# A change to a kernel

A Trainium2 kernel in raw Bass. Each change is traced through the code before it is run; then its result is given, and at the end why.

## The inputs

From the reference program:

~~~python
D_MODEL = 1024
BATCH = 1
SEQ = 256
DEPTH = 2
N_A_LAYERS = DEPTH // 2
N_B_LAYERS = DEPTH - N_A_LAYERS
CONV_WIDTH = 3
D_FF = ((8 * D_MODEL // 3 + 127) // 128) * 128
HEAD_DIM = 128
N_HEADS = D_MODEL // HEAD_DIM
BLOCK_SIZE = 256
TOP_K_BLOCKS = 3
Q_CHUNK = 128
EPS = 1e-6
kernel_name = "yoco_shortconv_moba_convffn"
_drawn_inputs = setup_inputs
def setup_inputs(seed: int = 0) -> dict:
    key = jax.random.key(seed)
    ks = jax.random.split(key, 16)
    D, F = D_MODEL, D_FF
    def nrm(k, shape, fan_in):
        return jax.random.normal(k, shape, jnp.float32) * (fan_in ** -0.5)
    def gain(k, shape):
        return 1.0 + 0.05 * jax.random.normal(k, shape, jnp.float32)
    return {
        "x": jax.random.normal(ks[0], (BATCH, SEQ, D), jnp.float32),
        "norm_mix": gain(ks[1], (DEPTH, D)),
        "norm_ffn": gain(ks[2], (DEPTH, D)),
        "ffn_w_up": nrm(ks[3], (DEPTH, D, 2 * F), D),
        "ffn_conv": nrm(ks[4], (DEPTH, CONV_WIDTH, F), CONV_WIDTH),
        "ffn_conv_b": 0.01 * jax.random.normal(ks[5], (DEPTH, F), jnp.float32),
        "ffn_w_down": nrm(ks[6], (DEPTH, F, D), F),
        "a_w_in": nrm(ks[7], (N_A_LAYERS, D, 3 * D), D),
        "a_conv": nrm(ks[8], (N_A_LAYERS, CONV_WIDTH, D), CONV_WIDTH),
        "a_w_out": nrm(ks[9], (N_A_LAYERS, D, D), D),
        "kv_norm": gain(ks[10], (D,)),
        "w_kv": nrm(ks[11], (D, 2 * D), D),
        "b_w_q": nrm(ks[12], (N_B_LAYERS, D, D), D),
        "b_w_o": nrm(ks[13], (N_B_LAYERS, D, D), D),
        "final_norm": gain(ks[14], (D,)),
    }
def setup_inputs(seed=0):
    import zlib
    import numpy as np
    out = dict(_drawn_inputs(seed))
    spreads = {}
    factors = {'ffn_conv_b': 8.0, 'kv_norm': 3.929}
    for name, (base, spread) in spreads.items():
        noise = np.random.default_rng([zlib.crc32(name.encode()), seed]).standard_normal(out[name].shape)
        drawn = base * np.exp(spread * noise) if base else spread * noise
        out[name] = __import__('jax').numpy.asarray(drawn.astype(out[name].dtype))
    for name, factor in factors.items():
        out[name] = (out[name] * factor).astype(out[name].dtype)
    return out
~~~

## The kernel

This version passes the check below. Parts that the changes do not touch are left out, as marked.

~~~python
from contextlib import ExitStack
import concourse.bass as bass
from concourse import mybir
F32 = mybir.dt.float32
F32R = mybir.dt.float32r
ALU = mybir.AluOpType
ACT = mybir.ActivationFunctionType
AX_X = mybir.AxisListType.X
P = 128
EPS = 1e-6
# ... lines 11 to 23 stand in the diff
    SCALE = float(P) ** -0.5
    SLOPE = [2.0 ** (-8.0 * (h + 1) / NH) for h in range(NH)]
    assert S == 2 * P and D == 1024 and UNITS * 2 * P == F and COLS == 2 * D and UNITS % 4 == 3
    A_IN, A_B, A_OUT = 0, KD, KD + KD // 2
    FFN = [A_OUT + KD // 2, 0]
    V0 = FFN[0] + 3 * UNITS
    KQ0 = V0 + KD // 2
# ... lines 31 to 36 stand in the diff
    assert TURN % RAW == 0 and TURN % SPLIT == 0
    AHEAD = [FFN[0] + 1, V0 + 1, FFN[1] + 1]
# ... lines 39 to 61 left out
    assert place(V0 - 2) == place(V0 + 2) == place(V0 + 6) and place(V0 - 1) == place(V0 + 3) == place(V0 + 5)
    def gate_slot(l, j):
# ... lines 64 to 75 stand in the diff
        def sb(name, shape, dt=F32):
            return ctx.enter_context(nc.sbuf_tensor(name, shape, dt))
        def sem(name):
            return ctx.enter_context(nc.semaphore(name))
        raw = sb("raw", [P, RAW, COLS])
        wgt = sb("wgt", [P, 2, SPLIT + 1, COLS], F32R)
        xs = sb("xs", [P, 2, D])
        hA = sb("hA", [P, 2, KD, S], F32R)
# ... lines 84 to 86 left out
        v_lo = sb("v_lo", [P, 2, D], F32R)
        kq_hi = sb("kq_hi", [P, 2, 2, 512], F32R)
# ... lines 89 to 103 stand in the diff
        tail_ms = sb("tail_ms", [P, 1])
        rstd = sb("rstd", [P, 2])
        minus_half = sb("minus_half", [P, 1])
        mx = sb("mx", [P, 2, 2])
        nbias = sb("nbias", [P, 2, 2])
# ... lines 109 to 118 stand in the diff
        whole = scratch[:, 1024:2048].rearrange("p (b e n) -> p b e n", b=2, e=2)
        a_whole = gain[:].rearrange("p (b e n) -> p b e n", b=2, e=2)
        act_hi = kq_hi[:].rearrange("p a b n -> p (a b n)").rearrange("p (u e n) -> p u e n", u=4, e=2)
        act_lo = kq_lo[:].rearrange("p a b n -> p (a b n)").rearrange("p (u e n) -> p u e n", u=4, e=2)
        pair = [ctx.enter_context(nc.psum_tensor(f"pair{i}", [P, 2, 512], F32)) for i in range(2)]
        acc = [[ctx.enter_context(nc.psum_tensor(f"acc{t}{h}", [P, 512], F32)) for h in range(2)] for t in range(2)]
        by_rows = [pair[t][:, 0, :] for t in range(2)]
        tr = [pair[h][:, 1, :] for h in range(2)]
# ... lines 127 to 137 stand in the diff
        w_lo_ready = sem("w_lo_ready")
        ahead_hi = sem("ahead_hi")
        ahead_lo = sem("ahead_lo")
# ... lines 141 to 150 stand in the diff
        c_scaled = sem("c_scaled")
        x_new = sem("x_new")
        squared = sem("squared")
# ... lines 154 to 156 left out
        normed_ready = sem("normed_ready")
        x_T = sem("x_T")
        kv_scaled = sem("kv_scaled")
        late_normed = sem("late_normed")
        opening_copied = sem("opening_copied")
# ... lines 162 to 172 stand in the diff
        a_sum = sem("a_sum")
        cx_ready = sem("cx_ready")
# ... lines 175 to 210 left out
        tail_scaled = sem("tail_scaled")
# ... lines 212 to 230 stand in the diff
            return 2 * (l * (UNITS - 1) + j - 1) + b + 1
        def head_bank(h):
            return pair[0][:, h % 2, :] if h >= NH - 2 else acc[h // 2 % 2][h % 2][:]
# ... lines 234 to 309 stand in the diff
                sp.wait_ge(tail_scaled, h + 1)
                sp.dma_start(out_rows[:, 1, cols], normed[:, 1, cols]).then_inc(stored, 16)
            sp.wait_ge(stored, 80)
        @block.gpsimd
        def _(pool):
# ... lines 315 to 317 left out
            pool.memset(ident[:], 0.0).then_inc(zeroed, 1)
            pool.memset(minus_half[:], -0.5).then_inc(zeroed, 1)
            pool.wait_ge(zeroed, 2)
            pool.affine_select(out=ident[:], in_=ident[:], compare_op=ALU.not_equal, fill=1.0, base=0,
                               pattern=[[-1, P]], channel_multiplier=1).then_inc(consts, 1)
            pool.wait_ge(first_hi, 1)
            early = [w[:, 0:COLS // 4] for w in split_slot(0)]
            pool.tensor_tensor(early[1], raw[:, 0, 0:COLS // 4], early[0].bitcast(F32), ALU.subtract).then_inc(early_lo, 1)
            for t in range(2):
                root(0, t)
            pool.wait_ge(inv_all_ready, 1)
            for i in range(KD // 2):
                pool.wait_ge(a_sum, a_turn(i, 0))
# ... lines 331 to 346 left out
        def _(act):
            def hi(s, turn=None):
                act.wait_ge(landed[s % RAW], after(16 * (s // RAW + 1), turn, 16 * (TURN // RAW)))
                if s >= SPLIT:
                    act.wait_ge(slot_done, after(before(s) + 1, turn, TURN))
                act.activation(split_slot(s)[0], raw[:, s % RAW, :], ACT.Copy).then_inc(w_hi_ready, 2 if s + 1 in AHEAD else 1)
            def hi_ahead(o):
# ... lines 354 to 357 left out
                act.activation(split_slot(s)[0], raw[:, s % RAW, :], ACT.Copy).then_inc(ahead_hi, 1)
            def square(z, t, h):
                part = xs[:, t, 512 * h:512 * h + 512]
                if z:
# ... lines 362 to 388 stand in the diff
            def boundary(r, n):
# ... lines 390 to 471 left out
            def exp(h):
                e = h % 2
                act.wait_ge(nbias_ready, h + 1)
                for t, cols in ((0, slice(0, 128)), (1, slice(128, 384))):
                    act.activation(logits[:, e, cols], logits[:, e, cols], ACT.Exp, bias=nbias[:, e, t:t + 1],
                                   scale=SCALE, accum_out=psums[:, e, t:t + 1]).then_inc(exp_ready, 1)
            def kq_copy(i):
                act.wait_ge(slot_done, KQ0 + i + 1)
# ... lines 480 to 486 stand in the diff
                act.activation(kq_hi[:, i // 2 % 2, i % 2, :].rearrange("p (e n) -> p e n", e=2), whole[:, i % 2],
                               ACT.Copy).then_inc(kq_hi_ready, 1)
# ... lines 489 to 494 left out
            def first_quarter_hi(q):
                act.wait_ge(*((first_landed[q], 16) if q < 3 else (landed[0], 16)))
                part = slice(q * COLS // 4, (q + 1) * COLS // 4)
                act.activation(split_slot(0)[0][:, part], raw[:, 0, part],
                               ACT.Copy).then_inc(first_hi if q < 3 else w_hi_ready, 1)
            def second_half_hi(g):
                act.wait_ge(*((landed[1], 16) if g else (second_landed, 16)))
# ... lines 502 to 540 stand in the diff
                hi(2 * i + 3)
                mixer_cross(i, 1)
# ... lines 543 to 554 left out
            load_gain(1)
# ... lines 556 to 561 stand in the diff
            v(0, 0)
            hi(V0 + 3)
# ... lines 564 to 630 left out
        def _(dve):
            def lo(s, turn=None):
                dve.wait_ge(w_hi_ready, after(s + 1, turn, TURN))
                whi, wlo = split_slot(s)
                dve.tensor_tensor(wlo, raw[:, s % RAW, :], whi.bitcast(F32),
                                  ALU.subtract).then_inc(w_lo_ready, 2 if s + 1 in AHEAD else 1)
# ... lines 637 to 642 left out
            def lo_ahead(o):
                dve.wait_ge(ahead_hi, o + 1)
                whi, wlo = split_slot(AHEAD[o])
                dve.tensor_tensor(wlo, raw[:, AHEAD[o] % RAW, :], whi.bitcast(F32), ALU.subtract).then_inc(ahead_lo, 1)
            def residual(r, t, h):
                dve.wait_ge(*((slot_done, LAST[r] + 1) if t and h else (acc_done, 3 * r + 2 * t + h + 1)))
                part = xs[:, t, 512 * h:512 * h + 512]
                if r:
                    dve.tensor_tensor(part, part, acc[t][h][:], ALU.add).then_inc(x_new, 1)
                else:
                    dve.wait_ge(rstd_ready, t + 1)
# ... lines 654 to 662 stand in the diff
            def apply_gain(n, t, h):
                dve.wait_ge(gain_in, 16 * (GAINED.index(n) + 1))
                dve.wait_ge(x_new, step4(STAT[n] - 1, t, h))
                cols = slice(512 * h, 512 * h + 512)
                dve.tensor_tensor(normed[:, t, cols], xs[:, t, cols], gain[:, cols], ALU.mult).then_inc(gained, 1)
            def normalise(n, t):
                dve.wait_ge(rstd_ready, 2 * STAT[n] + t + 1)
                for h in range(2):
                    cols = slice(512 * h, 512 * h + 512)
                    if n == 2:
                        dve.wait_ge(x_new, step4(1, t, h))
                        dve.tensor_scalar(normed[:, t, cols], xs[:, t, cols], rstd[:, t:t + 1], None,
                                          ALU.mult).then_inc(normed_ready, 1)
                    else:
                        dve.wait_ge(gained, step4(GAINED.index(n), t, h))
                        dve.tensor_scalar(normed[:, t, cols], normed[:, t, cols], rstd[:, t:t + 1], None,
# ... lines 679 to 694 stand in the diff
                                      ALU.subtract).then_inc(h_lo_ready, 1)
# ... lines 696 to 779 left out
            def a_whole_sum(i, b):
                dve.wait_ge(a_cross, a_turn(i, b))
                dve.tensor_tensor(a_whole[:, b], a_whole[:, b], main[b], ALU.add).then_inc(a_sum, 1)
            c_all, cx = a_whole[:, 0], a_whole[:, 1]
            def conv_a(i):
                dve.wait_ge(a_sum, a_turn(i, 1))
                dve.wait_ge(c_scaled, i + 1)
                dve.tensor_tensor(cx, c_all, cx, ALU.mult).then_inc(cx_ready, 1)
# ... lines 788 to 794 stand in the diff
                                             in1=conv_out[:, f, 1:S], op0=ALU.mult, op1=ALU.add).then_inc(a_conv_op, 1)
                    dve.wait_ge(a_conv_op, 2 * f + 2)
                    dve.scalar_tensor_tensor(out=conv_out[:, f, 2:S], in0=cx[:, e, 0:S - 2], scalar=tap[0],
                                             in1=conv_out[:, f, 2:S], op0=ALU.mult, op1=ALU.add).then_inc(a_conv_done, 1)
# ... lines 799 to 831 left out
            def normal_probs(h):
# ... lines 833 to 835 left out
                dve.wait_ge(rinv_ready, h + 1)
# ... lines 837 to 852 stand in the diff
                dve.tensor_tensor(wlo, raw[:, 0, q * COLS // 4:(q + 1) * COLS // 4], whi.bitcast(F32),
                                  ALU.subtract).then_inc(first_lo if q < 3 else w_lo_ready, 1)
            def second_half_lo(g):
                dve.wait_ge(*((w_hi_ready, 2) if g else (second_hi, 1)))
# ... lines 857 to 892 stand in the diff
                lo(2 * i + 3)
                a_whole_sum(i, 1)
# ... lines 895 to 1003 left out
        def _(pe):
# ... lines 1005 to 1009 left out
            def wait_slot(s, turn=None):
                if s in AHEAD:
                    pe.wait_ge(ahead_lo, AHEAD.index(s) + 1)
                    return
                pe.wait_ge(w_lo_ready, after(s + 1, turn, TURN))
            def project(s, b, hid, halves):
# ... lines 1016 to 1027 left out
                    return last
                for turn_of, run in enumerate((narrow, both) if b else (both, narrow)):
# ... lines 1030 to 1041 stand in the diff
                    for k in ks:
                        w = slice(256 * k + P * e, 256 * k + P * e + P)
                        pe.matmul(pair[b][:, e, :].rearrange("p (a n) -> p a n", a=2), whi[:, w], hA[:, :, k, :],
                                  start=k == 0, stop=False)
            def part_narrow(s, b, ks):
                wlo = split_slot(s)[1]
                for e in range(2):
                    for k in ks:
                        w = slice(256 * k + P * e, 256 * k + P * e + P)
                        last = pe.matmul(pair[b][:, e, 0:S], wlo[:, w], hA[:, 0, k, :], start=False, stop=k == KD - 1)
                return last
            def rows_of_two(s, t, n=None, late=None):
# ... lines 1054 to 1056 left out
                for g in range(2):
                    for k in range(4 * g, 4 * g + 4):
                        w = slice(256 * k, 256 * k + 256)
# ... lines 1060 to 1072 stand in the diff
                ah, al = [part[:, P * t:P * t + P] for part in left[e]]
                wh, wl = [[w[:, D * e + 512 * h:D * e + 512 * h + 512] for h in range(2)] for w in split_slot(s)]
# ... lines 1075 to 1078 left out
                for h in range(2):
                    last = pe.matmul(acc[t][h][:], al, wh[h], start=False, stop=h == closes)
# ... lines 1081 to 1089 stand in the diff
                    last.then_inc(x_T, 1)
            def accumulate_half(s, left, t, h, closes=True):
                whi, wlo = split_slot(s)
# ... lines 1093 to 1177 left out
            def ffn(l, n):
                open_two(FFN[l], n)
                two_after_opening(gate_slot(l, 1), l)
                gate_up(l, 2)
                pe.wait_ge(squared, step4(2 * l + 1, 1, 1))
                down(l, 2)
                for j in range(3, UNITS):
                    gate_up(l, j)
                    down(l, j)
                j = UNITS - 2
                U = l * UNITS + j
                ends = (FFN[l] + 3 * UNITS - 2, act_pair(j), (act_lo_ready, U + 1), act_pair(j + 1), (act_lo_ready, U + 2))
                if l:
# ... lines 1191 to 1244 stand in the diff
            for k in range(KD // 2):
                pe.wait_ge(a_sum, a_turn(KD // 2 - 1 + k // 2, k % 2))
# ... lines 1247 to 1259 left out
            rows_of_two(V0 + 2, 1).then_inc(slot_done, 2)
            wait_slot(KQ0)
# ... lines 1262 to 1268 stand in the diff
                dst = head_bank(h)
# ... lines 1270 to 1322 left out
            out_rows_of(1, 0).then_inc(slot_done, 1)
            weigh(2 * p)
# ... lines 1325 to 1342 stand in the diff
~~~

## The check

Each version is built for the chip and then run in the instruction-level simulator with its race detector on. The run must end, and the outputs must be finite and agree with the reference within bounds. A version can fail by a data race, a semaphore race, a deadlock, NaN or inf, wrong values, a read of memory that it has not written, or a refusal by the build. The simulator fills memory that was never written with NaN and refuses most reads of bytes that still belong to an earlier tile. The race detector takes semaphore waits and drains, with what follows from them, as order. Queue order serves between TensorE's matmuls and transposes, except in the row-tile case below; on another engine it does not order a compute instruction's write after an earlier compute instruction's read, whatever the distance. It also counts as data races, when nothing orders them, two engines on one PSUM bank and 32-partition quadrant, reads included; two matmuls from different row tiles of one tiling mode into one bank and quadrant; and two Pool instructions in which different Q7 cores both read or both write the same 16 partitions, the cores being counted from each operand's start partition. A wait on an engine's compute instruction covers its earlier compute instructions. Most reads of SBUF or PSUM bytes last written under another tensor's name are refused, padding included.

## Change 1, to the kernel above

~~~diff
--- before.py
+++ after.py
@@ -11,13 +11,30 @@
 RAW = 6
 SPLIT = 3
 MASKED = -1e30
-def build(nc, x, norm_mix, norm_ffn, ffn_w_up, ffn_conv, ffn_conv_b, ffn_w_down,
-          a_w_in, a_conv, a_w_out, kv_norm, w_kv, b_w_q, b_w_o, final_norm, out):
+def slot_order(D, F):
+    units = F // 256
+    order = []
+    for i in range(D // 256):
+        order += [("a_w_in", 0, D + 256 * i, False), ("a_w_in", 0, 2 * D + 256 * i, False)]
+    order += [("a_w_in", 0, 256 * i, False) for i in range(D // 256)]
+    order += [("a_w_out", 0, 256 * i, True) for i in range(D // 256)]
+    def ffn(l):
+        pieces = []
+        for j in range(units):
+            pieces += [("ffn_w_up", l, 256 * j, False), ("ffn_w_up", l, F + 256 * j, False)]
+            if j >= 2:
+                pieces.append(("ffn_w_down", l, 256 * (j - 2), True))
+        return pieces + [("ffn_w_down", l, 256 * j, True) for j in (units - 2, units - 1)]
+    order += ffn(0)
+    order += [("w_kv", None, D + 256 * i, False) for i in (0, 1, 3, 2)]
+    for i in range(D // 256):
+        order += [("w_kv", None, 256 * i, False), ("b_w_q", 0, 256 * i, False)]
+    order += [("b_w_o", 0, 256 * i, True) for i in range(D // 256)]
+    return order + ffn(1)
+def build(nc, x, start_x, weights, params, norm_ffn, final_norm, out, F, TAPS):
     _, S, D = x.shape
-    F = ffn_conv.shape[2]
     KD = D // P
     NH = D // P
-    TAPS = ffn_conv.shape[1]
     UNITS = F // (2 * P)
     FT = F // P
     COLS = KD * 256
@@ -31,6 +48,7 @@
     O0 = KQ0 + KD
     FFN[1] = O0 + KD // 2
     SLOTS = FFN[1] + 3 * UNITS
+    assert tuple(weights.shape) == (SLOTS, P, COLS)
     LOOPED = 4
     TURN = 3 * LOOPED
     TURNS = (UNITS - 3) // LOOPED
@@ -64,12 +82,6 @@
         return FFN[l] + (2 * j if j < 2 else 3 * j - 2)
     def after(n, turn, step):
         return n if turn is None else n + step * turn
-    def rows(w):
-        return w.rearrange("(k p) n -> p k n", p=P)
-    in_rows, aout_rows = rows(a_w_in[0]), rows(a_w_out[0])
-    kv_rows, q_rows, o_rows = rows(w_kv), rows(b_w_q[0]), rows(b_w_o[0])
-    up_rows = [rows(ffn_w_up[l]) for l in range(2)]
-    down_rows = [rows(ffn_w_down[l]) for l in range(2)]
     x_rows = x[0].rearrange("(t p) n -> p t n", p=P)
     out_rows = out[0].rearrange("(t p) n -> p t n", p=P)
     with ExitStack() as ctx:
@@ -89,15 +101,13 @@
         kq_lo = sb("kq_lo", [P, 2, 2, 512], F32R)
         pt_hi = sb("pt_hi", [P, 2, 384], F32R)
         pt_lo = sb("pt_lo", [P, 2, 384], F32R)
-        scratch = sb("scratch", [P, 2 * D])
+        staged = sb("staged", [P, KD + 2 * D])
         gain = sb("gain", [P, D])
         dist = sb("dist", [P, 384])
         ident = sb("ident", [P, P])
-        par_rows = sb("par_rows", [P, 3, P])
-        a_par = sb("a_par", [P, (TAPS + 1) * KD])
-        g_par = sb("g_par", [P, KD])
+        warm_tile = sb("warm_tile", [P, P])
+        par = sb("par", [P, TAPS * KD + 2 * ((TAPS + 1) * FT + KD)])
         inv_ms = sb("inv_ms", [P, 2])
-        f_par = sb("f_par", [P, 2, (TAPS + 1) * FT + KD])
         sumsq = sb("sumsq", [P, 2, 2])
         msq = sb("msq", [P, 2, 2])
         tail_sq = sb("tail_sq", [P, 1])
@@ -109,10 +119,14 @@
         psums = sb("psums", [P, 2, 2])
         rinv = sb("rinv", [P, 2, 2])
         hB = wgt[:, :, SPARE, :].rearrange("p a (k n) -> p a k n", k=KD)
-        normed = scratch[:].rearrange("p (t n) -> p t n", t=2)
+        g_par = staged[:, 0:KD]
+        scratch = staged[:, KD:KD + 2 * D]
+        x_T0 = scratch.rearrange("p (k n) -> p k n", k=KD)
+        a_par = par[:, 0:TAPS * KD]
+        f_par = par[:, TAPS * KD:].rearrange("p (l n) -> p l n", l=2)
+        normed = scratch.rearrange("p (t n) -> p t n", t=2)
         inv_all = dist[:, 0:S]
-        x_scaled = scratch[:].rearrange("p (h t k n) -> p h t k n", h=2, t=2, k=4)
-        conv_out = scratch[:].rearrange("p (f n) -> p f n", f=KD)
+        conv_out = scratch.rearrange("p (f n) -> p f n", f=KD)
         glu = scratch[:, 0:1024].rearrange("p (b e n) -> p b e n", b=2, e=2)
         logits = scratch[:, 0:768].rearrange("p (e n) -> p e n", e=2)
         opening = scratch[:, 1024:2048].rearrange("p (t n) -> p t n", t=2)
@@ -127,11 +141,12 @@
         main = [pair[b][:, :, 0:256] for b in range(2)]
         cross = [pair[b][:, :, 256:512] for b in range(2)]
         landed = [sem(f"landed{r}") for r in range(RAW)]
-        x_in = [[sem(f"x_in_{t}{h}") for h in range(2)] for t in range(2)]
+        x_in = [sem(f"x_in_{t}") for t in range(2)]
+        x_T_in = [sem(f"x_T_in{q}") for q in range(4)]
         gain_in = sem("gain_in")
         gained = sem("gained")
-        g_par_in = sem("g_par_in")
         par_in = sem("par_in")
+        warmed = sem("warmed")
         consts = sem("consts")
         zeroed = sem("zeroed")
         w_hi_ready = sem("w_hi_ready")
@@ -141,10 +156,6 @@
         slot_done = sem("slot_done")
         rows_done = sem("rows_done")
         acc_done = sem("acc_done")
-        g_par_T = sem("g_par_T")
-        g_par_ready = sem("g_par_ready")
-        par_T = sem("par_T")
-        par_ready = sem("par_ready")
         inv_ready = sem("inv_ready")
         inv_T = sem("inv_T")
         inv_all_ready = sem("inv_all_ready")
@@ -162,11 +173,16 @@
         opening_T = sem("opening_T")
         first_landed = [sem(f"first_landed{q}") for q in range(3)]
         second_landed = sem("second_landed")
+        third_landed = sem("third_landed")
+        start_hi_ready = sem("start_hi_ready")
+        start_lo_ready = sem("start_lo_ready")
         first_hi = sem("first_hi")
         early_lo = sem("early_lo")
         first_lo = sem("first_lo")
         second_hi = sem("second_hi")
         second_lo = sem("second_lo")
+        third_hi = sem("third_hi")
+        third_lo = sem("third_lo")
         h_hi_ready = sem("h_hi_ready")
         h_lo_ready = sem("h_lo_ready")
         a_cross = sem("a_cross")
@@ -212,19 +228,18 @@
         def split_slot(s):
             return wgt[:, 0, place(s), :], wgt[:, 1, place(s), :]
         STAT = [0, 1, 2, 2, 3, 4]
-        GAIN = [norm_mix[0], norm_ffn[0], kv_norm, norm_mix[1], norm_ffn[1], final_norm]
+        GAIN = {1: norm_ffn[0], 4: norm_ffn[1], 5: final_norm}
         HID = [hA, hA, hA, hB, hA]
         LAST = [A_OUT + KD // 2 - 1, FFN[0] + 3 * UNITS - 1, O0 + KD // 2 - 1, FFN[1] + 3 * UNITS - 1]
         GAINED = [1, 4, 5]
+        def hidden(n, t, h):
+            return step4(n - 1, t, h)
         def turned(n, t, h):
-            return step4(n if n < 3 else n - 1, t, h)
+            return hidden(n if n < 3 else n - 1, t, h)
         def by_feature(t, h):
             return normed[:, t, 512 * h:512 * h + 512].rearrange("p (k n) -> p k n", k=4)
         def step4(n, t, h):
             return 4 * n + 2 * t + h + 1
-        def start_step(t, h):
-            return 2 * h + t + 1
-        BY_HALF = [(t, h) for h in range(2) for t in range(2)]
         def a_turn(i, b):
             return 2 * i + b + 1
         def f_turn(l, j, b):
@@ -234,76 +249,37 @@
         block = ctx.enter_context(nc.Block())
         @block.sync
         def _(sp):
-            def load(s, src, turn=None):
+            def load(s):
                 if s >= RAW:
-                    sp.wait_ge(w_lo_ready, after(s - RAW + 1, turn, TURN))
+                    sp.wait_ge(w_lo_ready, s - RAW + 1)
                 if s == RAW:
                     sp.wait_ge(early_lo, 1)
-                sp.dma_start(raw[:, s % RAW, :].rearrange("p (k n) -> p k n", k=src.shape[1]), src).then_inc(landed[s % RAW], 16)
-            def wide(w, c0):
-                return w[:, :, bass.ds(c0, 256)]
-            def ffn_loads(l, j, turn=None):
-                s, at = gate_slot(l, j), after(j, turn, LOOPED)
-                load(s, wide(up_rows[l], at * 256), turn)
-                load(s + 1, wide(up_rows[l], at * 256 + F), turn)
-                if j >= 2:
-                    load(s + 2, down_rows[l][:, bass.ds(at * 2 - 4, 2), :], turn)
-            def ffn_stream(l):
-                for j in range(3):
-                    ffn_loads(l, j)
-                with sp.Fori(0, TURNS) as turn:
-                    for j in range(3, 3 + LOOPED):
-                        ffn_loads(l, j, turn)
-                for i in range(2):
-                    j = UNITS - 2 + i
-                    load(FFN[l] + 3 * UNITS - 2 + i, down_rows[l][:, 2 * j:2 * j + 2, :])
-            def x_block(t, h):
-                sp.dma_start(xs[:, t, 512 * h:512 * h + 512], x_rows[:, t, 512 * h:512 * h + 512]).then_inc(x_in[t][h], 16)
+                sp.dma_start(raw[:, s % RAW, :], weights[s]).then_inc(landed[s % RAW], 16)
+            def load_half(s, g, landing):
+                part = slice(g * COLS // 2, (g + 1) * COLS // 2)
+                sp.dma_start(raw[:, s, part], weights[s, :, part]).then_inc(landing, 16)
+            def x_columns(q):
+                part = slice(KD + 512 * q if q else 0, KD + 512 * (q + 1))
+                sp.dma_start(staged[:, part], start_x[:, part]).then_inc(x_T_in[q], 16)
             def first_quarter(q):
-                part = raw[:, 0, :].rearrange("p (q k n) -> p q k n", q=4, n=256)[:, q]
-                sp.dma_start(part, in_rows[:, 2 * q:2 * q + 2, D:D + 256]).then_inc(first_landed[q] if q < 3 else landed[0], 16)
-            x_block(0, 0)
-            x_block(1, 0)
-            first_quarter(0)
-            x_block(0, 1)
-            first_quarter(1)
-            x_block(1, 1)
-            first_quarter(2)
-            first_quarter(3)
-            halves = raw[:, 1, :].rearrange("p (g k n) -> p g k n", g=2, n=256)
-            for g, landing in enumerate((second_landed, landed[1])):
-                sp.dma_start(halves[:, g], in_rows[:, 4 * g:4 * g + 4, 2 * D:2 * D + 256]).then_inc(landing, 16)
-                if g == 0:
-                    sp.dma_start(par_rows[KD:(TAPS + 1) * KD, 0, :],
-                                 a_conv[0].rearrange("t (k n) -> (t k) n", n=P)).then_inc(par_in, 16)
-                    for l in range(2):
-                        sp.dma_start(par_rows[0:TAPS * FT, 1 + l, :],
-                                     ffn_conv[l].rearrange("t (k n) -> (t k) n", n=P)).then_inc(par_in, 16)
-                        sp.dma_start(par_rows[TAPS * FT:(TAPS + 1) * FT, 1 + l, :],
-                                     ffn_conv_b[l].rearrange("(k n) -> k n", n=P)).then_inc(par_in, 16)
-                    for l, weight in enumerate((kv_norm, norm_mix[1])):
-                        sp.dma_start(par_rows[(TAPS + 1) * FT:(TAPS + 1) * FT + KD, 1 + l, :],
-                                     weight.rearrange("(k n) -> k n", n=P)).then_inc(par_in, 16)
-            load(2, wide(in_rows, D + 256))
-            load(3, wide(in_rows, 2 * D + 256))
-            for i in range(2, KD // 2):
-                load(A_IN + 2 * i, wide(in_rows, D + 256 * i))
-                load(A_IN + 2 * i + 1, wide(in_rows, 2 * D + 256 * i))
-            for i in range(KD // 2):
-                load(A_B + i, wide(in_rows, 256 * i))
-            for i in range(KD // 2):
-                load(A_OUT + i, aout_rows[:, 2 * i:2 * i + 2, :])
-            ffn_stream(0)
-            for i in range(KD // 2):
-                load(V0 + i, wide(kv_rows, D + 256 * (0, 1, 3, 2)[i]))
-            for i in range(KD // 2):
-                load(KQ0 + 2 * i, wide(kv_rows, 256 * i))
-                load(KQ0 + 2 * i + 1, wide(q_rows, 256 * i))
-            for i in range(KD // 2):
-                load(O0 + i, o_rows[:, 2 * i:2 * i + 2, :])
-            ffn_stream(1)
+                part = slice(q * COLS // 4, (q + 1) * COLS // 4)
+                sp.dma_start(raw[:, 0, part], weights[0, :, part]).then_inc(first_landed[q] if q < 3 else landed[0], 16)
+            def x_tile(t):
+                sp.dma_start(xs[:, t, :], x_rows[:, t, :]).then_inc(x_in[t], 16)
+            for q in range(4):
+                x_columns(q)
+                first_quarter(q)
+            load_half(1, 0, second_landed)
+            load_half(1, 1, landed[1])
+            x_tile(0)
+            load_half(2, 0, third_landed)
+            x_tile(1)
+            load_half(2, 1, landed[2])
+            sp.dma_start(par[:], params).then_inc(par_in, 16)
+            for s in range(3, SLOTS):
+                load(s)
             for h in range(2):
-                sp.wait_ge(normed_ready, step4(5, 0, h))
+                sp.wait_ge(normed_ready, hidden(5, 0, h))
                 sp.dma_start(out_rows[:, 0, 512 * h:512 * h + 512],
                              normed[:, 0, 512 * h:512 * h + 512]).then_inc(stored, 16)
             for h, cols in enumerate((slice(0, 512), slice(768, 1024))):
@@ -362,27 +338,24 @@
                     act.wait_ge(x_new, step4(z - 1, t, h))
                     spare = acc[t][h][:]
                 else:
-                    act.wait_ge(x_in[t][h], 16)
-                    if t or h:
-                        act.wait_ge(squared, start_step(t, h) - 1)
-                    spare = gain[:, 0:512]
+                    act.wait_ge(x_in[t], 16)
+                    spare = acc[t][h][:]
                 act.activation(spare, part, ACT.Square, accum_out=sumsq[:, t, h:h + 1]).then_inc(squared, 1)
-            def start_hi(t, h):
-                act.wait_ge(normed_ready, start_step(t, h))
-                act.activation(hA[:, 0, 4 * h:4 * h + 4, P * t:P * t + P], x_scaled[:, h, t],
-                               ACT.Copy).then_inc(h_hi_ready, 1)
+            def start_hi(k):
+                act.wait_ge(x_T_in[k // 2], 16)
+                act.activation(hA[:, 0, k, :], x_T0[:, k, :], ACT.Copy, scale=g_par[:, k:k + 1]).then_inc(start_hi_ready, 1)
             def h_hi(n, t, h):
                 if n == 2:
                     act.wait_ge(kv_scaled, 2 * t + h + 1)
                 elif n == 3:
-                    act.wait_ge(normed_ready, step4(3, t, h))
+                    act.wait_ge(normed_ready, hidden(3, t, h))
                 else:
                     act.wait_ge(x_T, turned(n, t, h))
                 part = by_feature(t, h) if n in (2, 3) else tr[h].rearrange("p (k n) -> p k n", k=4)
                 act.activation(HID[n][:, 0, 4 * h:4 * h + 4, P * t:P * t + P], part, ACT.Copy).then_inc(h_hi_ready, 1)
             def load_gain(n):
                 if n > 1:
-                    act.wait_ge(normed_ready, step4(GAINED[GAINED.index(n) - 1], 1, 1))
+                    act.wait_ge(normed_ready, hidden(GAINED[GAINED.index(n) - 1], 1, 1))
                 else:
                     act.wait_ge(gated, KD // 2)
                 act.dma_start(gain[:], GAIN[n].rearrange("(a n) -> a n", a=1).to_broadcast([P, D])).then_inc(gain_in, 16)
@@ -480,7 +453,7 @@
                 if i >= 2:
                     act.wait_ge(kq_lo_ready, i - 1)
                 else:
-                    act.wait_ge(h_lo_ready, step4(3, 1, i))
+                    act.wait_ge(h_lo_ready, hidden(3, 1, i))
                 act.activation(whole[:, i % 2], cross[i % 2], ACT.Copy).then_inc(kq_cross, 1)
             def kq(i):
                 act.wait_ge(kq_sum, i + 1)
@@ -502,39 +475,41 @@
                 part = slice(g * COLS // 2, (g + 1) * COLS // 2)
                 act.activation(split_slot(1)[0][:, part], raw[:, 1, part],
                                ACT.Copy).then_inc(w_hi_ready if g else second_hi, 1)
-            act.dma_start(par_rows[0:KD, 0, :], norm_mix[0].rearrange("(k n) -> k n", n=P)).then_inc(g_par_in, 16)
+            def third_half_hi(g):
+                act.wait_ge(*((landed[2], 16) if g else (third_landed, 16)))
+                part = slice(g * COLS // 2, (g + 1) * COLS // 2)
+                act.activation(split_slot(2)[0][:, part], raw[:, 2, part],
+                               ACT.Copy).then_inc(w_hi_ready if g else third_hi, 1)
+            for k in range(4):
+                start_hi(k)
+            for q in (1, 2, 3):
+                first_quarter_hi(q)
+                if q < 3:
+                    start_hi(2 * q + 2)
+                    start_hi(2 * q + 3)
+            second_half_hi(0)
+            second_half_hi(1)
             square(0, 0, 0)
-            start_hi(0, 0)
-            start_hi(1, 0)
-            first_quarter_hi(0)
-            first_quarter_hi(1)
-            start_hi(0, 1)
-            start_hi(1, 1)
-            first_quarter_hi(2)
-            first_quarter_hi(3)
-            second_half_hi(0)
-            square(0, 1, 0)
-            second_half_hi(1)
             square(0, 0, 1)
-            square(0, 1, 1)
             def mixer_cross(i, b):
                 if i < KD // 2:
                     act.wait_ge(slot_done, A_IN + 2 * i + b + 1)
                     if i:
                         act.wait_ge(*((a_conv_done, 2 * i) if b else (cx_ready, i)))
-                    elif b == 0:
-                        act.wait_ge(squared, 4)
                 else:
                     act.wait_ge(slot_done, A_B + 2 * (i - KD // 2) + b + 1)
                     k = 2 * (i - KD // 2) + b
                     act.wait_ge(*((gated, k - 1) if k >= 2 else (a_conv_done, KD) if k else (cx_ready, KD // 2)))
                 act.activation(a_whole[:, b], cross[b], ACT.Copy).then_inc(a_cross, 1)
             mixer_cross(0, 0)
-            hi(2)
+            third_half_hi(0)
+            square(0, 1, 0)
+            square(0, 1, 1)
+            mixer_cross(0, 1)
+            third_half_hi(1)
             act.wait_ge(inv_T, 1)
             act.activation(inv_all, acc[0][0][:, 0:S], ACT.Copy).then_inc(inv_all_ready, 1)
             hi(3)
-            mixer_cross(0, 1)
             hi(4)
             for i in range(1, KD // 2):
                 mixer_cross(i, 0)
@@ -556,6 +531,7 @@
             hi(A_OUT + 2)
             hi(A_OUT + 3)
             hi(A_OUT + 4)
+            act.wait_ge(par_in, 16)
             boundary(0, 1)
             ffn(0)
             shared_boundary()
@@ -654,9 +630,9 @@
                     dve.scalar_tensor_tensor(out=part, in0=acc[t][h][:], scalar=rstd[:, t:t + 1], in1=part,
                                              op0=ALU.mult, op1=ALU.add).then_inc(x_new, 1)
             def mean_square(z, t):
-                dve.wait_ge(squared, step4(z, t, 0) if z else start_step(t, 0))
+                dve.wait_ge(squared, step4(z, t, 0))
                 dve.tensor_scalar(msq[:, t, 0:1], sumsq[:, t, 0:1], 1.0 / D, EPS, ALU.mult, ALU.add).then_inc(ms_part, 1)
-                dve.wait_ge(squared, step4(z, t, 1) if z else start_step(t, 1))
+                dve.wait_ge(squared, step4(z, t, 1))
                 dve.wait_ge(ms_part, 2 * z + t + 1)
                 dve.tensor_scalar(msq[:, t, 1:2], sumsq[:, t, 1:2], 1.0 / D, msq[:, t, 0:1],
                                   ALU.mult, ALU.add).then_inc(ms_full, 1)
@@ -679,16 +655,16 @@
                                           ALU.mult).then_inc(normed_ready, 1)
             def feature_scale(n, t):
                 for h in range(2):
-                    dve.wait_ge(x_T, step4(2, t, h))
+                    dve.wait_ge(x_T, hidden(2, t, h))
                     if n == 3:
-                        dve.wait_ge(h_lo_ready, step4(2, t, h))
+                        dve.wait_ge(h_lo_ready, hidden(2, t, h))
                     at = (TAPS + 1) * FT + 4 * h
                     weights = f_par[:, n - 2, at:at + 4].unsqueeze(2).to_broadcast([P, 4, P])
                     dve.tensor_tensor(by_feature(t, h), acc[t][h][:].rearrange("p (k n) -> p k n", k=4), weights,
                                       ALU.mult).then_inc(kv_scaled if n == 2 else normed_ready, 1)
             def h_lo(n, t):
                 for h in range(2):
-                    dve.wait_ge(h_hi_ready, step4(n, t, h))
+                    dve.wait_ge(h_hi_ready, hidden(n, t, h))
                     dve.tensor_tensor(HID[n][:, 1, 4 * h:4 * h + 4, P * t:P * t + P],
                                       by_feature(t, h) if n in (2, 3) else tr[h].rearrange("p (k n) -> p k n", k=4),
                                       HID[n][:, 0, 4 * h:4 * h + 4, P * t:P * t + P].bitcast(F32),
@@ -788,7 +764,7 @@
                 dve.wait_ge(cx_ready, i + 1)
                 for e in range(2):
                     f = 2 * i + e
-                    tap = [a_par[:, (c + 1) * KD + f:(c + 1) * KD + f + 1] for c in range(TAPS)]
+                    tap = [a_par[:, c * KD + f:c * KD + f + 1] for c in range(TAPS)]
                     dve.tensor_scalar(conv_out[:, f, :], cx[:, e, :], tap[2], None, ALU.mult).then_inc(a_conv_op, 1)
                     dve.wait_ge(a_conv_op, 2 * f + 1)
                     dve.scalar_tensor_tensor(out=conv_out[:, f, 1:S], in0=cx[:, e, 0:S - 1], scalar=tap[1],
@@ -837,16 +813,14 @@
                 for t, cols in ((0, slice(0, 128)), (1, slice(128, 384))):
                     dve.tensor_scalar(logits[:, e, cols], logits[:, e, cols], rinv[:, e, t:t + 1], None,
                                       ALU.mult).then_inc(probs_ready, 1)
-            def scaled(t, h):
-                dve.wait_ge(x_T, start_step(t, h))
-                weights = g_par[:, 4 * h:4 * h + 4].unsqueeze(2).to_broadcast([P, 4, P])
-                dve.tensor_tensor(x_scaled[:, h, t], acc[t][h][:].rearrange("p (k n) -> p k n", k=4), weights,
-                                  ALU.mult).then_inc(normed_ready, 1)
-            def start_lo(t, h):
-                dve.wait_ge(h_hi_ready, start_step(t, h))
-                cols = slice(P * t, P * t + P)
-                dve.tensor_tensor(hA[:, 1, 4 * h:4 * h + 4, cols], x_scaled[:, h, t],
-                                  hA[:, 0, 4 * h:4 * h + 4, cols].bitcast(F32), ALU.subtract).then_inc(h_lo_ready, 1)
+            def start_lo(k):
+                dve.wait_ge(start_hi_ready, k + 1)
+                dve.scalar_tensor_tensor(out=hA[:, 1, k, :], in0=x_T0[:, k, :], scalar=g_par[:, k:k + 1],
+                                         in1=hA[:, 0, k, :].bitcast(F32), op0=ALU.mult,
+                                         op1=ALU.subtract).then_inc(start_lo_ready, 1)
+            def start_weights():
+                dve.wait_ge(first_landed[0], 16)
+                dve.tensor_copy(split_slot(0)[0][:, 0:COLS // 4], raw[:, 0, 0:COLS // 4]).then_inc(first_hi, 1)
             def first_quarter_lo(q):
                 dve.wait_ge(*((first_hi, q + 1) if q < 3 else (w_hi_ready, 1)))
                 whi, wlo = [w[:, q * COLS // 4:(q + 1) * COLS // 4] for w in split_slot(0)]
@@ -857,36 +831,34 @@
                 whi, wlo = [w[:, g * COLS // 2:(g + 1) * COLS // 2] for w in split_slot(1)]
                 dve.tensor_tensor(wlo, raw[:, 1, g * COLS // 2:(g + 1) * COLS // 2], whi.bitcast(F32),
                                   ALU.subtract).then_inc(w_lo_ready if g else second_lo, 1)
-            dve.wait_ge(g_par_T, 1)
-            dve.tensor_copy(g_par[:], pair[1][:, 0, 0:KD]).then_inc(g_par_ready, 1)
-            dve.wait_ge(g_par_ready, 1)
-            scaled(0, 0)
-            scaled(1, 0)
-            start_lo(0, 0)
-            start_lo(1, 0)
-            scaled(0, 1)
-            first_quarter_lo(1)
-            scaled(1, 1)
-            start_lo(0, 1)
-            start_lo(1, 1)
-            for q in range(2, 4):
+            def third_half_lo(g):
+                dve.wait_ge(*((w_hi_ready, 3) if g else (third_hi, 1)))
+                whi, wlo = [w[:, g * COLS // 2:(g + 1) * COLS // 2] for w in split_slot(2)]
+                dve.tensor_tensor(wlo, raw[:, 2, g * COLS // 2:(g + 1) * COLS // 2], whi.bitcast(F32),
+                                  ALU.subtract).then_inc(w_lo_ready if g else third_lo, 1)
+            dve.memset(warm_tile[:], 1.0).then_inc(warmed, 1)
+            start_lo(0)
+            start_weights()
+            for k in range(1, 4):
+                start_lo(k)
+            for q in range(1, 4):
                 first_quarter_lo(q)
+                if q < 3:
+                    start_lo(2 * q + 2)
+                    start_lo(2 * q + 3)
             second_half_lo(0)
+            a_whole_sum(0, 0)
+            second_half_lo(1)
             mean_square(0, 0)
+            third_half_lo(0)
             mean_square(0, 1)
             dve.wait_ge(ms_full, 2)
             dve.reciprocal(inv_ms[:], msq[:, :, 1]).then_inc(inv_ready, 1)
-            second_half_lo(1)
-            a_whole_sum(0, 0)
-            lo(2)
-            dve.wait_ge(par_T, 1)
-            dve.tensor_copy(a_par[:], acc[0][1][:, 0:(TAPS + 1) * KD]).then_inc(par_ready, 1)
-            for l in range(2):
-                dve.tensor_copy(f_par[:, l, :], acc[1][l][:, 0:(TAPS + 1) * FT + KD]).then_inc(par_ready, 1)
-            dve.wait_ge(par_ready, 3)
+            a_whole_sum(0, 1)
+            third_half_lo(1)
+            dve.wait_ge(par_in, 16)
+            conv_a(0)
             lo(3)
-            a_whole_sum(0, 1)
-            conv_a(0)
             lo(4)
             for i in range(1, KD // 2):
                 a_whole_sum(i, 0)
@@ -1030,12 +1002,6 @@
                     for e in halves:
                         last = run(e, turn_of == 0)
                 return last
-            def start_transposes(t, h):
-                pe.wait_ge(x_in[t][h], 16)
-                for k in range(4):
-                    last = pe.transpose(acc[t][h][:, P * k:P * k + P],
-                                        xs[:, t, 512 * h + P * k:512 * h + P * k + P], ident[:])
-                last.then_inc(x_T, 1)
             def part_both(s, b, ks):
                 whi = split_slot(s)[0]
                 for e in range(2):
@@ -1060,13 +1026,13 @@
                         if late and k == KD - 1:
                             late()
                         if n is not None and k % 4 == 0:
-                            pe.wait_ge(h_hi_ready, step4(n, t, g))
+                            pe.wait_ge(h_hi_ready, hidden(n, t, g))
                         for part in range(2):
                             pe.matmul(dst, hA[:, 0, k, tok], wgt[:, part, a:b + 1:b - a, w], start=k == 0 and part == 0, stop=False)
                     for k in range(4 * g, 4 * g + 4):
                         w = slice(256 * k, 256 * k + 256)
                         if n is not None and k % 4 == 0:
-                            pe.wait_ge(h_lo_ready, step4(n, t, g))
+                            pe.wait_ge(h_lo_ready, hidden(n, t, g))
                         last = pe.matmul(dst, hA[:, 1, k, tok], wgt[:, 0, a:b + 1:b - a, w], start=False, stop=k == KD - 1)
                 return last
             def accumulate(s, left, t, e, first=False, closes=None):
@@ -1081,9 +1047,9 @@
                 return last
             def transposes(n, t):
                 for h in range(2):
-                    pe.wait_ge(*((late_normed, 1) if (n, t, h) == (2, 1, 1) else (normed_ready, step4(n, t, h))))
-                    if n or t:
-                        pe.wait_ge(h_lo_ready, step4(n, t, h) - 2)
+                    pe.wait_ge(*((late_normed, 1) if (n, t, h) == (2, 1, 1) else (normed_ready, hidden(n, t, h))))
+                    if n > 1 or t:
+                        pe.wait_ge(h_lo_ready, hidden(n, t, h) - 2)
                     for k in range(4):
                         last = pe.transpose((acc[t][h] if n == 2 else tr[h])[:, P * k:P * k + P],
                                             normed[:, t, 512 * h + P * k:512 * h + P * k + P], ident[:])
@@ -1191,54 +1157,49 @@
                     finish_last(*ends)
                 else:
                     finish(*ends, 2)
-            pe.wait_ge(consts, 1)
-            def warm(count):
-                for _ in range(count):
-                    pe.matmul(pair[1][:, 1, 0:P], ident[:], ident[:], start=True, stop=True)
-            warm(1)
-            pe.wait_ge(g_par_in, 16)
-            pe.transpose(pair[1][:, 0, 0:KD], par_rows[0:KD, 0, :], ident[0:KD, 0:KD]).then_inc(g_par_T, 1)
+            pe.wait_ge(warmed, 1)
+            for _ in range(16):
+                pe.matmul(pair[1][:, 1, 0:P], warm_tile[:], warm_tile[:], start=True, stop=True)
             def first_both(q):
-                pe.wait_ge(*((first_hi, q + 1) if q < 3 else (w_hi_ready, 1)))
-                part_both(0, 0, (2 * q, 2 * q + 1))
+                for k in (2 * q, 2 * q + 1):
+                    pe.wait_ge(start_lo_ready, k + 1)
+                    if k % 2 == 0:
+                        pe.wait_ge(*((first_hi, q + 1) if q < 3 else (w_hi_ready, 1)))
+                    part_both(0, 0, (k,))
             def first_narrow(q):
                 pe.wait_ge(*((early_lo, 1) if q == 0 else (first_lo, q) if q < 3 else (w_lo_ready, 1)))
                 return part_narrow(0, 0, (2 * q, 2 * q + 1))
-            warm(2)
-            start_transposes(0, 0)
-            warm(1)
-            start_transposes(1, 0)
-            warm(3)
-            start_transposes(0, 1)
-            pe.wait_ge(h_lo_ready, start_step(1, 0))
             first_both(0)
-            start_transposes(1, 1)
-            first_both(1)
-            first_narrow(0)
-            first_narrow(1)
-            pe.wait_ge(h_lo_ready, start_step(1, 1))
-            first_both(2)
-            first_both(3)
-            first_narrow(2)
+            for q in range(1, 4):
+                first_both(q)
+                first_narrow(q - 1)
             first_narrow(3).then_inc(slot_done, 1)
             for g in range(2):
                 pe.wait_ge(*((w_hi_ready, 2) if g else (second_hi, 1)))
                 part_both(1, 1, range(4 * g, 4 * g + 4))
+            for g in range(2):
+                pe.wait_ge(*((w_lo_ready, 2) if g else (second_lo, 1)))
+                last = part_narrow(1, 1, range(4 * g, 4 * g + 4))
+            last.then_inc(slot_done, 1)
+            pe.wait_ge(a_sum, a_turn(0, 0))
+            for g in range(2):
+                pe.wait_ge(*((w_hi_ready, 3) if g else (third_hi, 1)))
+                part_both(2, 0, range(4 * g, 4 * g + 4))
+            pe.wait_ge(consts, 1)
             pe.wait_ge(inv_ready, 1)
             for t in range(2):
                 last = pe.transpose(acc[0][0][:, P * t:P * t + P], inv_ms[:, t:t + 1].to_broadcast([P, P]), ident[:])
             last.then_inc(inv_T, 1)
-            pe.wait_ge(par_in, 16 * 7)
-            R0, R1 = (TAPS + 1) * KD, (TAPS + 1) * FT + KD
-            pe.transpose(acc[0][1][:, 0:R0], par_rows[0:R0, 0, :], ident[0:R0, 0:R0])
-            for l in range(2):
-                last = pe.transpose(acc[1][l][:, 0:R1], par_rows[0:R1, 1 + l, :], ident[0:R1, 0:R1])
-            last.then_inc(par_T, 1)
             for g in range(2):
-                pe.wait_ge(*((w_lo_ready, 2) if g else (second_lo, 1)))
-                last = part_narrow(1, 1, range(4 * g, 4 * g + 4))
+                pe.wait_ge(*((w_lo_ready, 3) if g else (third_lo, 1)))
+                last = part_narrow(2, 0, range(4 * g, 4 * g + 4))
             last.then_inc(slot_done, 1)
-            for i in range(1, KD // 2):
+            pe.wait_ge(a_sum, a_turn(0, 1))
+            pe.wait_ge(w_hi_ready, 4)
+            part_both(3, 1, range(KD))
+            wait_slot(3)
+            part_narrow(3, 1, range(KD)).then_inc(slot_done, 1)
+            for i in range(2, KD // 2):
                 for b in range(2):
                     pe.wait_ge(a_sum, a_turn(i - 1, b))
                     wide_slot(A_IN + 2 * i + b, b, hA)
@@ -1262,7 +1223,7 @@
             pe.wait_ge(v_lo_ready, 3)
             project(KQ0, 0, hA, (0, 1)).then_inc(slot_done, 1)
             pe.wait_ge(v_lo_ready, 4)
-            pe.wait_ge(h_lo_ready, step4(3, 1, 1))
+            pe.wait_ge(h_lo_ready, hidden(3, 1, 1))
             wide_slot(KQ0 + 1, 1, hB)
             def scores(h):
                 e, par = h % 2, h // 2 % 2
@@ -1325,18 +1286,35 @@
             weigh(2 * p + 1)
             finish(O0 + 2, mix_pair(2), (mix_lo_ready, KD // 2 + 6), mix_pair(3), (mix_lo_ready, KD // 2 + 8), 4)
             ffn(1, 4)
-_INS = ["x", "norm_mix", "norm_ffn", "ffn_w_up", "ffn_conv", "ffn_conv_b", "ffn_w_down", "a_w_in", "a_conv",
-        "a_w_out", "kv_norm", "w_kv", "b_w_q", "b_w_o", "final_norm"]
 def kernel(**inputs):
     import numpy as np
     import concourse.bacc as bacc
     from concourse.bass_utils import run_bass_kernel_spmd
+    named = {name: np.asarray(a) for name, a in inputs.items()}
+    D, F, TAPS = named["x"].shape[2], named["ffn_conv"].shape[2], named["a_conv"].shape[1]
+    def columns(a):
+        return a.reshape(-1, P).T
+    def slot(name, layer, at, by_rows):
+        w = named[name] if layer is None else named[name][layer]
+        if by_rows:
+            return w[at:at + 256].reshape(2, P, D).transpose(1, 0, 2).reshape(P, -1)
+        return w[:, at:at + 256].reshape(D // P, P, 256).transpose(1, 0, 2).reshape(P, -1)
+    arrays = {
+        "in_x": named["x"],
+        "in_start_x": np.concatenate([columns(named["norm_mix"][0])]
+                                     + [named["x"][0].T.reshape(D // P, P, -1).transpose(1, 0, 2).reshape(P, -1)], axis=1),
+        "in_weights": np.stack([slot(*piece) for piece in slot_order(D, F)]),
+        "in_params": np.concatenate([columns(named["a_conv"][0])]
+                                    + [columns(row) for l, norm in enumerate((named["kv_norm"], named["norm_mix"][1]))
+                                       for row in (named["ffn_conv"][l], named["ffn_conv_b"][l], norm)], axis=1),
+        "in_norm_ffn": named["norm_ffn"],
+        "in_final_norm": named["final_norm"],
+    }
     nc = bacc.Bacc("TRN2", target_bir_lowering=False, num_devices=1)
-    arrays, args = {}, []
-    for name in _INS:
-        a = np.ascontiguousarray(inputs[name])
-        arrays[f"in_{name}"] = a
-        args.append(nc.dram_tensor(f"in_{name}", a.shape, mybir.dt.from_np(a.dtype), kind="ExternalInput").ap())
+    args = []
+    for name in arrays:
+        a = arrays[name] = np.ascontiguousarray(arrays[name])
+        args.append(nc.dram_tensor(name, a.shape, mybir.dt.from_np(a.dtype), kind="ExternalInput").ap())
     args.append(nc.dram_tensor("out", arrays["in_x"].shape, F32, kind="ExternalOutput").ap())
-    build(nc, *args)
+    build(nc, *args, F, TAPS)
     return run_bass_kernel_spmd(nc, [arrays], core_ids=[0]).results[0]["out"]
~~~

### Trace

1. The hunks in order.
   - `slot_order` is added, and `build` takes packed `weights`, `start_x` and `params`.
   - An assert on `weights.shape` is added, and the row views go.
   - Buffers: `scratch` and `g_par` become parts of `staged`; `par` replaces `a_par`, `f_par` and `par_rows`; `warm_tile` is new.
   - Semaphores: `x_in[t]`, `x_T_in[q]`, `warmed`, `third_*`, `start_hi_ready` and `start_lo_ready` come in; the `g_par_*`, `par_T` and `par_ready` ones go.
   - `hidden` lowers waits on `normed_ready`, `h_hi_ready`, `h_lo_ready` and `x_T` by 4.
   - SP: an unrolled stream of whole slots; slots 0 to 2 arrive in parts.
   - ACT: `square(0,..)` spills into `acc[t][h]`; `start_hi(k)`; `third_half_hi`; a new opening order.
   - DVE: `start_lo(k)`, `start_weights`, `third_half_lo`, tap index `c * KD + f`.
   - PE: opening transposes go; slots 0 to 3 are emitted by hand.
   - Host: packing of the arrays.

2. Does the packed order match the slots? D=1024 and F=2816 give KD=8, UNITS=11, FT=22. A_IN takes 8 slots, A_B 4, A_OUT 4, so FFN[0]=16. An FFN is 22+9+2=33 pieces, so V0=49, KQ0=53, O0=61, FFN[1]=65, SLOTS=98. The list gives 16+33+4+8+4+33=98. Inside an FFN, j=2 puts up pieces at 4 and 5 and down(0) at 6; `3 * j - 2` gives 4, and j=3 gives 7. V columns keep (0,1,3,2). Matching contents.

3. Is the unrolled `load(s)` safe? Slot 6 waits `w_lo_ready >= 1` and `early_lo >= 1`, slot 23 waits 18, slot 97 waits 92. These are the values of the looped form. `landed[2]` gets 16 only from the second half of slot 2, as `third_landed` takes the first; slot 8 then expects 32. The raw buffer counts hold.

4. Operands and space. `staged` (8224 bytes a partition), `par` (216 columns, 864 bytes) and `warm_tile` (512) replace 8192+1536+128+32+768, so the total shrinks. `start_hi` reads SBUF with a `[P,1]` scale, which the Trainium skill's ScalarE page lists as a legal per-partition pointer operand. `start_lo` uses an fp32 pointer scalar. `a_par` columns 0 to 23 hold taps 0..2 times KD, so `c * KD + f` is right. Each `f_par` row is 66+22+8=96 columns: taps, bias, norm. The layout agrees with `at = (TAPS + 1) * FT + 4 * h`.

5. First reads of the new x. `x_columns(0)` brings `g_par` and k=0,1; q brings k=2q, 2q+1. `start_hi(k)` waits `x_T_in[k // 2]`, so k=0, 3 and 7 wait q=0, 1, 3. `g_par` is covered by the k=0 wait. DVE's `start_lo(k)` waits `start_hi_ready, k + 1`, which carries the landing. Closed by that wait.

6. Can `conv_out` overwrite `x_T0` too soon? `conv_a(0)` writes columns read by `start_lo(0)` and `start_hi(0)`. It waits `a_sum`, which follows `a_cross`, `slot_done` and PE's `start_lo_ready` waits up to 8. Each earlier reader has therefore completed. Closed.

7. `square(0,t,h)` writes `acc[t][h]` in PSUM. PE next writes `acc[0][0]` after `inv_ready`; that follows `mean_square(0, 1)`, which waits `squared` up to `step4(0,1,1)`=4. ACT reads the bank only after `inv_T`. No bank overlap there.

8. Do the lowered counts hold? `start_hi`/`start_lo` no longer touch `h_hi_ready` or `h_lo_ready`; `scaled` no longer raises `normed_ready`, nor `start_transposes` `x_T`. Each lost exactly 4. `transposes(1,1)` at h=0 waits `h_lo_ready >= 3-2 = 1`, the n=1, t=0, h=0 half, which is the earlier user of `tr[0]`. At t=0 no wait on an n=0 count is left. The left-out functions that wait on these names cannot be checked.

9. Deadlock over the opening? PE finishes slots 0 and 1 on first and second parts. ACT then passes `mixer_cross(0, 0)`, `third_half_hi(0)`, the squares, `mixer_cross(0, 1)` and `third_half_hi(1)` before waiting `inv_T`. DVE raises `inv_ready` before `a_whole_sum(0, 1)`. PE reaches `inv_T` needing only `a_sum` 1, `third_hi` 1, `w_hi_ready` 3, `consts` and `inv_ready`, all raised earlier. `conv_a(0)` waits `c_scaled`, whose producer is left out; `inv_all_ready` ahead of it needs nothing later from DVE. No cycle appears.

10. Banks: slot 2 reuses `pair[0]` after `pe.wait_ge(a_sum, a_turn(0, 0))`=1, slot 3 reuses `pair[1]` after 2. ACT's `cross` read precedes DVE's sum through `a_cross`. The warm matmuls on `pair[1]` precede slot 1 in PE's own queue, and k=0 starts each region. Closed.

11. Who raises `first_hi`? Before, ACT did all of q=0,1,2 in one in-order queue, so value 1 meant quarter 0. Now DVE does quarter 0: `dve.tensor_copy(split_slot(0)[0][:, 0:COLS // 4], ...).then_inc(first_hi, 1)`. ACT does `first_quarter_hi(1)` and `(2)`, also `.then_inc(first_hi if q < 3 else w_hi_ready, 1)`. Does anything order DVE's increment before ACT's first?
   - DVE's chain: `warmed` memset, `start_lo(0)` on `start_hi_ready >= 1`, then `first_landed[0]`.
   - ACT's chain: `start_hi(0..3)` on `x_T_in[0]` and `x_T_in[1]`, then `first_landed[1]`.
   - ACT waits on nothing from DVE there. SP's issue order gives no order between DVE's copy and ACT's activation either.

12. Which waits rely on it? Pool has `pool.wait_ge(first_hi, 1)` and then reads `early[0]`, the quarter DVE writes. PE has, at k=0, `pe.wait_ge(*((first_hi, q + 1) ...))` with q=0, after `start_lo_ready >= 1`. That earlier wait covers `start_lo(0)` only, which precedes `start_weights` on DVE. If ACT's quarter 1 finishes first, value 1 is reached with quarter 0 unwritten, and both waits pass. At q=1 PE's wait for 2 follows `start_lo_ready >= 3`, which covers `start_weights`; at q=2 the value 3 needs all. The value-1 waits are faulty.

13. Could usual timing hide it? DVE's copy is likely to finish first in simulated time, since ACT has three more activations and a later DMA. That settles values, not order: the two increments stay concurrent, and the wait for 1 can be met by either.

14. Weighing. Contents, counts, space and bank reuse close as far as printed. The fault is `first_hi`, raised by DVE and ACT without order while Pool and PE wait for 1. The ambiguity is there on every schedule and is met in the first instructions. An unordered read of quarter 0 would be its consequence, so a data race is the second candidate. The forecast is a semaphore race.

Verdict before the run: it fails with a semaphore race (chance of passing: 7 in 100).

### Result

The version failed with a semaphore race.

~~~text
SemaphoreRace: Activation (I-324) increments semaphore 147:first_hi from 1 to 2 and is not ordered after PE (I-2566)'s wait for it >= 1, which can be met by DVE (I-1322) (incremented it to 1) and also by this update: on hardware the wait may pass after either.
~~~

## Trying a fix

Steps 11 and 12 found this: DVE's `start_weights` takes `first_hi` to 1, while Activation's `first_quarter_hi(1)`, here 1 to 2, is unordered with it. PE's wait for 1 may count either. Activation must increment after DVE's increment; one wait serves PE and Pool and keeps every count.

~~~diff
--- before.py
+++ after.py
@@ -483,4 +483,5 @@
             for k in range(4):
                 start_hi(k)
+            act.wait_ge(first_hi, 1)
             for q in (1, 2, 3):
                 first_quarter_hi(q)
~~~

Both ACT increments now follow DVE's, so value 1 always means quarter 0 and the values 2 and 3 keep their meaning. DVE reaches `start_weights` with only `start_hi(0)` and `first_landed[0]`, both ahead of or independent of the new wait, so no cycle forms. No count or space changes. The remaining risk is a second fault behind this one, likely in left-out lines that use the lowered counts. Chance of passing: 85 in 100.

The patched version passed the check.

The pass confirms that ordering Activation behind DVE's copy closes the race for PE and Pool, with no second fault in the check; the patched version was not run on a chip. The fault is cured with more order than needed: quarters 1 and 2, and all that follows on Activation, now wait for DVE's copy. "Activation must increment after DVE's increment" is too strong: a separate semaphore for quarter 0 would also serve.

## Why change 1 failed

The deciding rule is that an increment which a wait did not count, but which can meet it in place of one it counted, must be ordered after that wait or after the increments it counted. In the passing kernel ACT raised all three counts of `first_hi` from one in-order queue, so 1 meant quarter 0.

The failing version could give wrong values on a chip: nothing orders DVE's copy before Activation's quarter 1, so quarter 1 may be ready first, and PE and Pool would then read an unwritten quarter 0. That order was not run.

The trace in hindsight. Step 11 decided it by asking who raises `first_hi`; step 12 picked out the two value-1 waits. Recounted: 98 slots, `par` at 216 columns, and 9600 bytes in the new buffers against 10656 in the old. Step 13's guess that DVE's copy finishes first agrees with the message. The patched version keeps the packing, the lowered counts and the bank reuse, and the opening order gains only one wait, so the conclusions of steps 2 to 10 stand as far as the check tests them. Steps 8 and 9 left functions and the `c_scaled` producer unseen; the pass settles those doubts for the check.

To carry over. When part of a sequence of increments moves to another engine, check every wait on that semaphore: unless the increments that a wait does not count come after that wait or after those it counts, its threshold no longer says which piece is ready.
